# A change to a kernel

A Trainium2 kernel in raw Bass. Each change is traced through the code before it is run; then its result is given, and at the end why.

## The inputs

From the reference program:

~~~python
D_MODEL = 1024
BATCH = 1
SEQ = 256
DEPTH = 1
GRID_W = 64
CTX_LEN = 256
N_HEADS = 8
N_KV_HEADS = 2
HEAD_DIM = 128
ROPE_THETA = 10000.0
Q_BLOCK = 128
CONV_DIM = 512
CONV_WIDTH = 31
FFN_DIM = 2816
FFN_CONV_WIDTH = 3
EPS = 1e-6
Q_DIM = N_HEADS * HEAD_DIM
KV_DIM = N_KV_HEADS * HEAD_DIM
IN_DIM = Q_DIM + 2 * KV_DIM + 2 * CONV_DIM + 2 * D_MODEL
SPLITS = (Q_DIM, Q_DIM + KV_DIM, Q_DIM + 2 * KV_DIM, Q_DIM + 2 * KV_DIM + 2 * CONV_DIM)
CHUNK = 64
HEAD_DIM_2 = 64
H_SB = 8
H_CH = 8
W_SB = H_SB * HEAD_DIM_2
W_CH = H_CH * HEAD_DIM_2
MIX_WIDTH = W_SB + W_CH
LOOKBACK = 8
BAND = (LOOKBACK + 1) * CHUNK
REL_CLIP = 128
D_FF = 2816
PLE_DIM = 256
NEG_INF = -1e30
_drawn_inputs = setup_inputs
def setup_inputs(seed=0):
    out = dict(first_inputs(seed))
    for name, value in second_inputs(seed + 1).items():
        if name != "x":
            out[name + "_2"] = value
    return out
def setup_inputs(seed=0):
    import zlib
    import numpy as np
    out = dict(_drawn_inputs(seed))
    spreads = {}
    factors = {'ctx': 3.254,
     'norm1_g': 8.0,
     'q_norm_g': 8.0,
     'k_norm_g': 8.0,
     'conv_dw_b': 6.132,
     'conv_ln_g': 23.648,
     'conv_ln_b': 23.872,
     'norm2_g': 6.739,
     'ffn_dw_b': 8.0,
     'rel_bias_2': 7.431,
     'g_ffn2_pre_2': 2.803,
     'g_ffn2_post_2': 4.09,
     'g_ple_post_2': 3.073}
    for name, (base, spread) in spreads.items():
        noise = np.random.default_rng([zlib.crc32(name.encode()), seed]).standard_normal(out[name].shape)
        drawn = base * np.exp(spread * noise) if base else spread * noise
        out[name] = __import__('jax').numpy.asarray(drawn.astype(out[name].dtype))
    for name, factor in factors.items():
        out[name] = (out[name] * factor).astype(out[name].dtype)
    return out
~~~

## The kernel

This version passes the check below. Parts that the changes do not touch are left out, as marked.

~~~python
from contextlib import ExitStack
import numpy as np
import concourse.bass as bass
from concourse import mybir
P = 128
D = 1024
KD = D // P
T = 256
TT = T // P
HD = 128
NH = 8
NKV = 2
# ... lines 13 to 17 left out
KF = F // P
# ... lines 19 to 23 left out
CH = 2048
NR = 4
# ... lines 26 to 37 left out
for _name, _rows in VROWS:
# ... lines 39 to 48 left out
for _h in range(NH):
# ... lines 50 to 53 left out
    if _h == 6:
        STAGES.append(("ln_bc", 0, 1))
    _turn = []
    for _ in range(MOD_PER_HEAD[_h]):
        _block, _k = MOD_BLOCKS[1 + len(MOD_AT) // KD], len(MOD_AT) % KD
        MOD_AT.append((_h, _block, _k))
        _turn.append((f"{_block}.{_k}", 1, int(_k == KD - 1)))
    _big = (f"g{_h + 1}", 1, 1) if _h + 1 < NH else ("convout0", 1, 2)
    STAGES += [_big] + _turn if _h == 4 else _turn + [_big]
    if _h == 5:
        STAGES.append(("ln_var", 0, 1))
# ... lines 65 to 68 left out
STAGES += [("wout", 4, 4), ("up0", 22, 22), ("down0", 11, 4), ("up1", 22, 22), ("down1", 11, 4)]
STAGES += [("qa", 2, 2), ("ka", 2, 2), ("va", 2, 2), ("qb", 2, 2), ("stick0", 0, 1), ("kb", 2, 2),
           ("vb", 2, 2), ("stick1", 0, 1), ("band0", 0, 1), ("band1", 0, 1), ("wout2", 4, 4),
           ("up2", 22, 22), ("proj", 1, 0), ("down2", 11, 4), ("gate", 4, 4)]
STREAM = [(_name, _j) for _name, _nc, _ in STAGES for _j in range(_nc)]
_ahead = ["g1", "g2"] + [f"g{_h}" for _h in range(3, NH)] + ["convout0", "convout1", "attnout0"]
_at = STREAM.index(("g0", 0)) + 1
STREAM = [_c for _c in STREAM if _c[0] not in _ahead and not _c[0].startswith("mod")]
_heads = [(_name, 0) for _name in _ahead[:2]]
# ... lines 78 to 80 left out
POS = {_chunk: _c for _c, _chunk in enumerate(STREAM)}
SPLIT, ACC, BANK = {}, {}, []
_s = _free = 0
for _name, _nc, _na in STAGES:
    SPLIT[_name], ACC[_name] = _s, len(BANK)
# ... lines 86 to 92 stand in the diff
    for _ in range(_na):
        BANK.append(_free)
        _free = (_free + 1) % _banks
N_SPLIT = _s
MOD_DONE = {_block: max(_h for _h, _b, _ in MOD_AT if _b == _block) for _block in MOD_BLOCKS[1:]}
MOD_N = {"modB": KD + 1, "modC": KD + 2}
# ... lines 99 to 109 stand in the diff
        _per = _nc // _runs
        if _name == "proj":
            _u += 1
            USED.append(("chunk_used", _u))
        elif _name in TOKEN_STAGES:
            if _j % _per == _per - 1:
                USED.append(("acc_ready", ACC[_name] + _na // _runs * (_j // _per + 1)))
            else:
                _u += 1
                USED.append(("chunk_used", _u))
        else:
            USED.append(("acc_ready", ACC[_name] + _na // _nc * (_j + 1)))
# ... lines 122 to 126 left out
for _name in MOD_BLOCKS[1:]:
    FREED[MOD_ACC[_name]] = ("mod_out", MOD_N[_name])
_freed("q", "q_norm", 1)
_freed("kv", "q_norm", 5)
# ... lines 131 to 148 left out
for _n, _name in enumerate(("down1", "wout2", "down2")):
    _freed(_name, "f_y", 4 * _n + 1)
for _n, _name in enumerate(("qa", "ka", "qb", "kb")):
# ... lines 152 to 158 left out
for _name in ("wout", "down0", "down1", "wout2", "down2", "gate"):
# ... lines 160 to 167 left out
SOURCE = {"q": [wide("w_in", 2 * r) for r in range(4)],
          "kv": [deep("w_in", 4 * r, NH * HD) for r in range(2)],
          "u": [square("w_in", U0 + CD * h + 256 * j) for j in range(2) for h in range(2)],
          "wout": [wide("w_out", 2 * r) for r in range(4)],
          "qa": [square("w_in_2", 256 * j) for j in range(2)],
          "ka": [square("w_in_2", W2 + 256 * j) for j in range(2)],
          "va": [deep("w_in_2", 4 * r, 2 * W2) for r in range(2)],
          "qb": [square("w_in_2", 3 * W2 + 256 * j) for j in range(2)],
          "kb": [square("w_in_2", 4 * W2 + 256 * j) for j in range(2)],
          "vb": [deep("w_in_2", 4 * r, 5 * W2) for r in range(2)],
          "wout2": [wide("w_out_2", 2 * r) for r in range(4)],
          "proj": [wide("w_ple_proj_2", 0)],
          "gate": [wide("w_ple_gate_2", 2 * r) for r in range(4)]}
# ... lines 181 to 184 left out
for _b, _name in enumerate(MOD_BLOCKS[1:]):
    for _k in range(KD):
        SOURCE[f"{_name}.{_k}"] = [("w_mod", _k, 1, (_b + 1) * MB * MW, MB * MW)]
for _j in range(4):
    SOURCE[f"attnout{_j}"] = [square("w_attn_out", 256 * _j)]
for _n, (_gate, _up) in enumerate(((("w_up", 0), ("w_up", F)), (("w_ffn1_gate_2", 0), ("w_ffn1_up_2", 0)),
                                   (("w_ffn2_gate_2", 0), ("w_ffn2_up_2", 0)))):
    SOURCE[f"up{_n}"] = [square(w, c0 + 256 * _j) for _j in range(NPAIR) for w, c0 in (_gate, _up)]
# ... lines 193 to 199 stand in the diff
sc_ready nm_ready p_exp p_rec p_scaled pt_ps pt_done a_hi a_lo g_raw g_sig yb_done ya_done mg_full mg_hi mg_lo
diag g1b_done g2b_ps g2b_done res_y res1 res2 cv_act cv_dve glu_act h_full h_hi h_lo
fin_ss fin_ri fin_x f_ss f_ri f_y f_x fgain
qk2 v2 z_ps z_abs z_exp z_ln sp_raw sp_ready arg_ready a_raw a_ready stick_o
b_ps b_z b_exp b_tps b_t band_o mx_ss mx_ri mx_scaled
p_ps pt_hi pt_lo pw_done gate_s e_y out_y out_x dve_chain pool_chain out_done""".split()
def build(nc, a):
    ctx = ExitStack()
    with ctx:
        def sb(name, shape, dt=F32, where=ctx):
            return where.enter_context(nc.sbuf_tensor(name, shape, dt))
        raw = [sb(f"raw{i}", [P, CH]) for i in range(NR)]
        whi = [sb(f"whi{i}", [P, CH], F32R) for i in range(NR)]
        wlo = [sb(f"wlo{i}", [P, CH], F32R) for i in range(NR)]
        X = sb("X", [P, TT, D])
        XN = sb("XN", [P, TT, D])
        FULL = sb("FULL", [P, KD, T])
        xhi = sb("x_hi", [P, KD, T], F32R)
        xlo = sb("x_lo", [P, KD, T], F32R)
        consts = sb("consts", [P, C_END])
        vt = sb("vt", [P, 3, P])
        sct = sb("sct", [P, KD, 32])
        modv = sb("modv", [P, 16, 2])
        mod2 = sb("mod2", [P, 32])
        gainA = sb("gainA", [P, 3, KD])
# ... lines 225 to 263 left out
        acc = ctx.enter_context(nc.psum_tensor("acc", [P, NR, 512], F32))
# ... lines 265 to 267 left out
        landed = [ctx.enter_context(nc.semaphore(f"landed{i}")) for i in range(NR)]
# ... lines 269 to 278 left out
        def accb(i):
            return acc[:, BANK[i], :]
# ... lines 281 to 283 left out
        full2 = FULL[:, :, :].rearrange("p a b -> p (a b)")
        xn2 = XN[:, :, :].rearrange("p a b -> p (a b)")
        stream = a["stream"]
        kind = []
        mods = 0
        for name, j in STREAM:
# ... lines 290 to 295 stand in the diff
            else:
                kind.append(("lo_done", SPLIT[name] + j + 1))
        conv = XN[:, 1, :].rearrange("p (k n) -> p k n", k=KC)
        block = ctx.enter_context(nc.Block())
        @block.sync
        def _(sp):
            def slot_free(c):
                if c >= NR:
                    sem, value = kind[c - NR]
                    sp.wait_ge(s[sem], value)
            def ring(c):
                slot_free(c)
                sp.dma_start(raw[c % NR][:, :], stream[c, :, :]).then_inc(landed[c % NR], 16)
            def first_block(k):
                if k >= 4:
                    sp.wait_ge(s["moda_ps"], k - 3)
# ... lines 312 to 316 left out
            ring(POS["q", 0])
            first_block(1)
            first_block(2)
            ring(POS["q", 1])
            first_block(3)
            first_block(4)
            ring(POS["q", 2])
            first_block(5)
            first_block(6)
            ring(POS["q", 3])
# ... lines 327 to 331 left out
            for name, j in STREAM[POS["u", 2]:]:
# ... lines 333 to 338 left out
                def pair_load(j, q):
                    sp.dma_start(raw[(c0 + q) % NR][:, :].rearrange("p (a n) -> p a n", a=1),
                                 stream[bass.ds(c0 + 2 * j + q % 2, 1), :, :].rearrange("a p n -> p a n"))\
                        .then_inc(landed[(c0 + q) % NR], 16)
# ... lines 343 to 345 left out
                with sp.Fori(1, 5) as m:
                    for q in range(4):
                        sp.wait_ge(s["lo_done"], SPLIT[name] + 4 * m + q - NR + 1)
# ... lines 349 to 359 left out
        def _(pool):
# ... lines 361 to 388 left out
            for w, gat, factor in ((0, HD, float(HD) ** -0.5), (2, 0, 1.0)):
# ... lines 390 to 398 left out
                if factor != 1.0:
                    pool.tensor_scalar(rope[:, w:w + 2, :], rope[:, w:w + 2, :], factor, None, ALU.mult)\
                        .then_inc(s["tables"], 1)
# ... lines 402 to 444 left out
            pool.wait_ge(s["acc_ready"], ACC["down1"] + 4)
# ... lines 446 to 471 left out
        def _(pe):
            def chunk_ready(n):
                pe.wait_ge(s["lo_done"], n + 1)
# ... lines 475 to 479 left out
            def product(out, xh, xl, wh, wl, x_stationary, start, stop):
                if x_stationary:
                    pe.matmul(out, xh, wh, start=start, stop=False)
                    pe.matmul(out, xh, wl, start=False, stop=False)
                    return pe.matmul(out, xl, wh, start=False, stop=stop)
                pe.matmul(out, wh, xh, start=start, stop=False)
                pe.matmul(out, wh, xl, start=False, stop=False)
                return pe.matmul(out, wl, xh, start=False, stop=stop)
# ... lines 488 to 497 left out
            def tiles_stage(si, i, xh=xhi, xl=xlo, kt=KD, banks=1, n=None):
                chunk_ready(si)
                for b in range(banks):
                    bank_free(i + b)
                    mm = feature_tiles(si, i + b, xh, xl, kt, b, n)
                    mm.then_inc(s["acc_ready"], 1)
            def token_stage(si0, i0, chunks, kt, nb, stats, total, k_ready=None, x_wait=None):
# ... lines 505 to 508 left out
                def multiply(c, x, order):
                    w = [r[(si0 + c) % NR][:, :].rearrange("p (k n) -> p k n", k=kt) for r in (whi, wlo)]
                    xh, xl, t = stats[x]
                    for k, b in order:
# ... lines 513 to 518 left out
                        if kk == total - 1:
                            mm.then_inc(s["acc_ready"], 1)
# ... lines 521 to 526 left out
                for c in range(chunks - 2):
# ... lines 528 to 530 left out
                    mm.then_inc(s["chunk_used"], 1)
                ready(chunks - 2)
                for x in range(len(stats)):
                    tile_ready(x)
                    mm = multiply(chunks - 2, x, by_row)
                    if x == len(stats) - 1:
                        mm.then_inc(s["chunk_used"], 1)
# ... lines 538 to 540 left out
            def mod_chunk(block, k, c):
                i = MOD_ACC[block]
                pe.wait_ge(landed[c % NR], 16 * (c // NR + 1))
# ... lines 544 to 548 left out
                mm.then_inc(s["mod_used" if k < KD - 1 else "acc_ready"], 1)
# ... lines 550 to 563 left out
            def x_ready(n, b):
                pe.wait_ge(s["xlo"], 4 * (n - 1) + b + 1)
            x_tiles = [(xhi, xlo, 0), (xhi, xlo, 1)]
            def first_mod(k):
# ... lines 568 to 575 left out
                mm.then_inc(s["moda_ps"], 1)
# ... lines 577 to 583 left out
            def x_transposes(t):
                pe.wait_ge(s["xn_ready"], t + 1)
                for k in range(KD):
                    mm = pe.transpose(acc[:, k // 2, (k % 2) * T + t * P:(k % 2) * T + (t + 1) * P],
                                      XN[:, t, k * P:(k + 1) * P], ident)
# ... lines 589 to 608 stand in the diff
            first_mod(0)
            x_transposes(1)
            first_turn(0)
            first_mod(1)
            first_turn(1)
            for k in range(2, KD - 1):
# ... lines 615 to 617 left out
            first_mod(KD - 1)
            first_turn(KD - 1)
# ... lines 620 to 622 left out
            def rope_transposes(u):
                heads = 4 if u < 4 else 2
                pe.wait_ge(s["q_rot"], u + 1)
                if u >= 4:
                    pe.wait_ge(s["q_t"], u - 3)
                for h in range(heads):
# ... lines 629 to 634 stand in the diff
            pe.wait_ge(s["q_t"], 4)
            transpose_tokens(1, CTX)
            def before_tile(x):
                if x == 2:
                    x_ready(1, 3)
                elif x == 3:
                    rope_transposes(4)
                    rope_transposes(5)
            token_stage(SPLIT["kv"], ACC["kv"], 2, 4, 1, x_tiles + [(side_hi, side_lo, 0), (side_hi, side_lo, 1)], KD,
# ... lines 644 to 655 left out
            def prob_transposes(h):
                for t in range(TT):
# ... lines 658 to 660 left out
                    for k in range(4):
                        mm = pe.transpose(tp[:, 2 + t, k * P:(k + 1) * P], half(FULL, t)[:, k * P:(k + 1) * P], ident)
                    mm.then_inc(s["pt_ps"], 1)
            PT = FULL[:, 4:8, :]
            def values(h):
# ... lines 666 to 673 left out
                mm.then_inc(s["acc_ready"], 1)
            sq = QT[:, 0:4, :]
            def ln_mean():
# ... lines 677 to 681 left out
                mm.then_inc(s["acc_ready"], 1)
            def ln_var():
# ... lines 684 to 690 left out
                mm.then_inc(s["acc_ready"], 1)
            def ln_broadcast():
# ... lines 693 to 698 left out
                mm.then_inc(s["acc_ready"], 1)
# ... lines 700 to 733 left out
            for j in range(4):
                tiles_stage(SPLIT[f"attnout{j}"], ACC[f"attnout{j}"], side_hi, side_lo)
                if j == 1:
                    pe.wait_ge(s["diag"], 1)
                    for b in range(2):
                        bank_free(ACC["g1b"] + b)
                        pe.matmul(accb(ACC["g1b"] + b), negone, half(XN, 2 + b), start=True, stop=True)\
                            .then_inc(s["acc_ready"], 1)
            token_stage(SPLIT["wout"], ACC["wout"], 4, 2, 2, x_tiles, KD,
                        lambda c: pe.wait_ge(s["mg_lo"], c + 1))
            def ffn_up(n):
                si, i = SPLIT[f"up{n}"], ACC[f"up{n}"]
                def chunk(m, q, norm=None):
# ... lines 747 to 759 left out
                    mm.then_inc(s["acc_ready"], 1)
# ... lines 761 to 825 left out
            token_stage(SPLIT["va"], ACC["va"], 2, 4, 1, x_tiles, KD)
# ... lines 827 to 830 left out
            weigh_values(ACC["stick0"], lambda h: sp4[:, h, :], v2t[0], 0).then_inc(s["acc_ready"], 1)
# ... lines 832 to 834 left out
            token_stage(SPLIT["vb"], ACC["vb"], 2, 4, 1, x_tiles, KD)
            pe.wait_ge(s["a_ready"], 2)
            weigh_values(ACC["stick1"], lambda h: sp4[:, h, :], v2t[0], GH).then_inc(s["acc_ready"], 1)
# ... lines 838 to 852 left out
            def band_values(h):
# ... lines 854 to 862 left out
                if h % GH == GH - 1:
                    mm.then_inc(s["acc_ready"], 1)
# ... lines 865 to 881 left out
            token_stage(SPLIT["wout2"], ACC["wout2"], 4, 2, 2, x_tiles, KD, mixer_ready)
# ... lines 883 to 893 left out
            mm.then_inc(s["chunk_used"], 1)
# ... lines 895 to 903 left out
            def gate_products(t, b, c):
# ... lines 905 to 913 left out
                if c == 3:
                    mm.then_inc(s["acc_ready"], 1)
            gate_transposes(0)
            for c in range(4):
# ... lines 918 to 920 left out
                pe.wait_ge(s["xlo"], 4 * 6 + c + 1)
                for b in range(2):
                    gate_products(0, b, c)
            for b in range(2):
                for c in range(4):
                    if b == 0:
                        pe.wait_ge(s["xlo"], 4 * 7 + c + 1)
                    gate_products(1, b, c)
        @block.scalar
        def _(act):
            n_split = [0]
            def split(si_slot, raw_slot, landed_at, used):
                act.wait_ge(landed[raw_slot], landed_at)
                if used is not None:
                    act.wait_ge(s[used[0]], used[1])
                act.copy(whi[si_slot][:, :], raw[raw_slot][:, :]).then_inc(s["hi_done"], 1)
            chunk_of = [c for c, (what, _) in enumerate(kind) if what == "lo_done"]
            def splits_to(n):
                while n_split[0] < min(n, N_SPLIT):
                    si = n_split[0]
                    c = chunk_of[si]
                    split(si % NR, c % NR, 16 * (c // NR + 1), USED[si - NR] if si >= NR else None)
                    n_split[0] += 1
            def bank_ready(i):
                act.wait_ge(s["acc_ready"], i + 1)
            def x_hi(n, gain, shift, dst, banks=range(4)):
                for b in banks:
                    act.wait_ge(s["xt_ps"], 4 * n + b + 1)
                    if gain is None:
                        ins = act.copy(dst[:, 2 * b:2 * b + 2, :], tp[:, b, :].rearrange("p (k n) -> p k n", k=2))
                    else:
                        for k in (2 * b, 2 * b + 1):
                            ins = act.activation(dst[:, k, :], tp[:, b, (k % 2) * T:(k % 2 + 1) * T], ACT.Identity,
                                                 scale=gain[:, k:k + 1], bias=0.0 if shift is None else shift(k))
                    ins.then_inc(s["xhi"], 1)
            act.dma_start(consts[:, 0:C_FIRST], a["consts"][:, 0:C_FIRST]).then_inc(s["const_in"], 16)
            act.wait_ge(s["vec_in"], 16)
            act.wait_ge(s["sct_zero"], 1)
            act.activation(sct[:, :, 0], vec("c", 8), ACT.Silu)
            act.activation(sct[:, :, 1], vec("c_ctx", 8), ACT.Silu).then_inc(s["silu_c"], 1)
            for t in range(TT):
                act.wait_ge(s[f"x_in{t}"], 16)
                act.activation(XN[:, t, :], X[:, t, :], ACT.Square, scale=float(D) ** -0.5,
                               accum_out=ss[:, t:t + 1]).then_inc(s["ss_ready"], 1)
# ... lines 965 to 988 stand in the diff
                    act.activation(junk[:, :, :].rearrange("p a b -> p (a b)"), CTX[:, t, :], ACT.Square, scale=float(D) ** -0.5,
                                   accum_out=ss[:, t:t + 1]).then_inc(s["ss_ready"], 1)
                for t in range(TT):
                    act.wait_ge(s["ri_ready"], TT + t + 1)
                    act.activation(CTX[:, t, :], CTX[:, t, :], ACT.Identity, scale=ri[:, t:t + 1])\
                        .then_inc(s["xn_ready"], 1)
            def unit_squares(u, i, heads, v_tile):
                bank_ready(i)
                if u:
                    act.wait_ge(s["q_ss"], u)
                if v_tile is not None:
                    act.copy(V[:, v_tile, :], accb(i)[:, NKV * HD:2 * NKV * HD]).then_inc(s["v_done"], 1)
# ... lines 1001 to 1003 left out
                for h in range(heads):
                    ins = act.activation(junk[:, h * HD:(h + 1) * HD], accb(i)[:, h * HD:(h + 1) * HD],
                                         ACT.Square, accum_out=qss[:, 4 * u + h:4 * u + h + 1])
                ins.then_inc(s["q_ss"], 1)
            def unit_out(u):
# ... lines 1009 to 1013 left out
                else:
                    t = (u - 4 + 2) % 4
                    dst = KT[:, :, t * P:(t + 1) * P]
                    ps = tp[:, u % 4, 0:NKV * P].rearrange("p (h n) -> p h n", h=NKV)
# ... lines 1018 to 1024 stand in the diff
                if j == 1:
                    splits_to(SPLIT["kv"] + 2)
                bank_ready(ACC["u"] + 2 * j + 1)
                act.activation(half(XN, j), accb(ACC["u"] + 2 * j + 1), ACT.Sigmoid)\
                    .then_inc(s["glu_sig"], 1)
                if j == 0:
                    splits_to(SPLIT["kv"] + 1)
                    context_norm()
            splits_to(SPLIT["g0"] + 1)
            x_hi(1, gainA[:, 1, :], lambda k: modv[:, k, 1:2], side_hi)
            splits_to(SPLIT["g0"] + 2)
            for u in range(4, 7):
                unit_squares(u, ACC["kv"] + u - 4, NKV, (u - 4 + 2) % 4)
            unit_out(4)
            unit_out(5)
            unit_squares(7, ACC["kv"] + 3, NKV, 1)
            unit_out(6)
            unit_out(7)
            def pv_hi(h):
                bank_ready(ACC[f"pv{h}"])
                act.copy(side_hi[:, h, :], accb(ACC[f"pv{h}"])[:, 0:T]).then_inc(s["a_hi"], 1)
            def g_out(h):
                bank_ready(ACC[f"g{h}"])
                act.copy(G[:, 2 * h:2 * h + 2, :], accb(ACC[f"g{h}"]).rearrange("p (q n) -> p q n", q=2))\
                    .then_inc(s["g_raw"], 1)
            PT = FULL[:, 4:8, :]
            for h in range(NH):
                for t in range(TT):
# ... lines 1053 to 1055 left out
                    act.activation(half(FULL, t), tp[:, t, :], ACT.Exp, bias=nmax[:, t:t + 1],
# ... lines 1057 to 1069 left out
                if h == 6:
                    act.wait_ge(s["ln_n"], 1)
                    for k in range(KC):
                        ins = act.activation(QT[:, k, :], conv[:, k, :], ACT.Silu, scale=vec("conv_ln_g", 1, k),
                                             bias=vec("conv_ln_b", 1, k))
                    ins.then_inc(s["ln_y"], 1)
                    act.wait_ge(s["ln_y"], 1)
                    act.copy(cvt_hi[:, :, :], QT[:, 0:4, :]).then_inc(s["ln_hi"], 1)
# ... lines 1078 to 1090 left out
            for j in range(4):
                splits_to(SPLIT["attnout0"] + 4 + j)
                act.wait_ge(s["mg_full"], j + 1)
                act.copy(xhi[:, 2 * j:2 * j + 2, :], FULL[:, 2 * j:2 * j + 2, :]).then_inc(s["mg_hi"], 1)
                if j == 1:
                    act.wait_ge(s["ln_lo"], 1)
                    for b in range(2):
                        bank_ready(ACC["g1b"] + b)
                        act.copy(bc[:, 0, b * 512:(b + 1) * 512], accb(ACC["g1b"] + b)).then_inc(s["g1b_done"], 1)
# ... lines 1100 to 1103 left out
            def ffn_up(n):
# ... lines 1105 to 1109 left out
                def pair(m, q, more):
                    j = 2 * m + q
                    g = i + 2 * q
                    act.wait_ge(s["acc_ready"], g + 4 * m + 1)
                    if n == 0:
                        for o in range(2):
                            w = 2 * j + o
                            act.activation(half(XN, q)[:, o * T:(o + 1) * T], accb(g)[:, o * T:(o + 1) * T],
                                           ACT.Identity, scale=vt[:, 2, bass.ds(KF + w, 1)],
                                           bias=vt[:, 2, bass.ds(3 * KF + w, 1)]).then_inc(s["cv_act"], 1)
# ... lines 1120 to 1123 left out
                    else:
                        act.activation(half(XN, 2 + q), accb(g), ACT.Silu).then_inc(s["glu_act"], 1)
# ... lines 1126 to 1130 left out
                    act.copy(hhi[:, bass.ds(2 * j, 2), :],
                             half(FULL, q).rearrange("p (o n) -> p o n", o=2)).then_inc(s["h_hi"], 1)
# ... lines 1133 to 1139 left out
            for b in range(2):
                act.wait_ge(s["g2b_ps"], b + 1)
                act.copy(bc[:, 1, b * 512:(b + 1) * 512], tp[:, 1 + b, :]).then_inc(s["g2b_done"], 1)
# ... lines 1143 to 1160 left out
            def qk_out(w, name):
                for j in range(2):
                    bank_ready(ACC[name] + j)
                    act.activation(qk2t[w][:, 2 * j:2 * j + 2, :],
                                   accb(ACC[name] + j).rearrange("p (q n) -> p q n", q=2),
                                   ACT.Copy, scale=HD2 ** -0.5 if w % 2 == 0 else 1.0).then_inc(s["qk2"], 1)
            ez = xn2[:, 0:GH * SC].rearrange("p (h n) -> p h n", h=GH)
            sp4 = full2[:, 0:GH * SC].rearrange("p (h n) -> p h n", h=GH)
            def stick_ln(g):
# ... lines 1170 to 1173 left out
                for h in range(GH):
                    act.activation(ez[:, h, :], ez[:, h, :], ACT.Exp, scale=-1.0).then_inc(s["z_exp"], 1)
                act.wait_ge(s["z_exp"], GH * (g + 1))
                for h in range(GH):
                    act.activation(ez[:, h, :], ez[:, h, :], ACT.Ln, bias=1.0).then_inc(s["z_ln"], 1)
# ... lines 1179 to 1182 left out
            def v_out(n, name):
                for t in range(TT):
                    bank_ready(ACC[name] + t)
                    act.copy(v2t[n][:, t, :], accb(ACC[name] + t)).then_inc(s["v2"], 1)
# ... lines 1187 to 1189 left out
            act.copy(phi[:, :, :], tp[:, 0, :].rearrange("p (k n) -> p k n", k=2)).then_inc(s["pt_hi"], 1)
# ... lines 1191 to 1207 left out
            def band_exp(h):
# ... lines 1209 to 1211 left out
                for t, (lo, hi) in enumerate(((0, P), (P, SC))):
                    ins = act.activation(bpt[:, h % 2, lo:hi], bz[:, h % 2, lo:hi], ACT.Exp,
                                         bias=bmax[:, 2 * h + t:2 * h + t + 1],
# ... lines 1215 to 1217 left out
            for h in range(H2):
# ... lines 1219 to 1221 left out
                act.copy(bt[:, h % 2, :], tp[:, 2 + h % 2, 0:SC]).then_inc(s["b_t"], 1)
# ... lines 1223 to 1232 left out
            def gate_hi(t):
                for b in range(4):
                    act.wait_ge(s["xt_ps"], 4 * (7 + t) + b + 1)
                    act.copy(xhi[:, 2 * b:2 * b + 2, t * P:(t + 1) * P],
                             tp[:, b, :].rearrange("p (k n) -> p k n", k=2)[:, :, t * P:(t + 1) * P])\
                        .then_inc(s["xhi"], 1)
# ... lines 1239 to 1241 left out
            for t in range(TT):
                for j in (2 * t, 2 * t + 1):
                    i = ACC["gate"] + j
                    bank_ready(i)
                    act.activation(half(XN, j), accb(i), ACT.Sigmoid).then_inc(s["gate_s"], 1)
                    act.wait_ge(s["e_y"], j + 1)
                    act.activation(MX[:, t, (j % 2) * 512:(j % 2 + 1) * 512], half(XN, j), ACT.Square,
                                   scale=float(D) ** -0.5, accum_out=fss2[:, j:j + 1]).then_inc(s["f_ss"], 1)
        @block.vector
        def _(dve):
            n_split, n_chain, n_shift = [0], [0], [0]
# ... lines 1253 to 1261 left out
            def splits_to(n):
                while n_split[0] < min(n, N_SPLIT):
                    si = n_split[0]
                    split(si % NR, chunk_of[si] % NR, si + 1)
                    n_split[0] += 1
            def bank_ready(i):
                dve.wait_ge(s["acc_ready"], i + 1)
# ... lines 1269 to 1279 left out
            def x_lo(n, gain, shift, dh, dl, banks=range(4)):
                for b in banks:
                    dve.wait_ge(s["xhi"], 4 * (n - 1) + b + 1)
                    if gain is None:
                        dve.tensor_tensor(dl[:, 2 * b:2 * b + 2, :], tp[:, b, :].rearrange("p (k n) -> p k n", k=2),
                                          dh[:, 2 * b:2 * b + 2, :], ALU.subtract).then_inc(s["xlo"], 1)
                        continue
                    dst = dl if shift is None else FULL
                    for k in (2 * b, 2 * b + 1):
                        ins = dve.scalar_tensor_tensor(dst[:, k, :], tp[:, b, (k % 2) * T:(k % 2 + 1) * T],
                                                       gain[:, k:k + 1], dh[:, k, :], ALU.mult, ALU.subtract)
                    if shift is not None:
                        ins.then_inc(s["shift_dve"], 1)
                        dve.wait_ge(s["shift_dve"], n_shift[0] + 1)
                        n_shift[0] += 1
                        for k in (2 * b, 2 * b + 1):
                            ins = dve.tensor_scalar(dl[:, k, :], FULL[:, k, :], shift(k), None, ALU.add)
                    ins.then_inc(s["xlo"], 1)
            dve.memset(sct[:, :, :], 0.0).then_inc(s["sct_zero"], 1)
            def mod_row(block):
                bank_ready(MOD_ACC[block])
                dve.tensor_copy(modrow[:, :], accb(MOD_ACC[block])).then_inc(s["mod_row"], 1)
            def mod_out(block):
# ... lines 1303 to 1305 left out
                bias = vec("b_mod", 16, 16 * n)
                dve.tensor_tensor(mod2[:, 16 * (n - 1):16 * n].rearrange("p (b q) -> p b q", b=MB),
                                  bias.rearrange("p (b q) -> p b q", b=MB), ps[:, :, :, 0], ALU.add)\
                    .then_inc(s["mod_out"], 1)
            def first_row(k):
                dve.wait_ge(s["moda_ps"], k + 1)
                dve.tensor_copy(modrow[:, (k % 2) * T:(k % 2 + 1) * T], tp[:, k % 2, 0:T]).then_inc(s["mod_row"], 1)
            def first_out(k):
                dve.wait_ge(s["mod_ps"], k + 1)
                by_part = modv[:, :, :].rearrange("p (q k) c -> p q k c", q=2)
                bias = vec("b_mod", 16).rearrange("p (q k c) -> p q k c", q=2, c=1)
                dve.tensor_tensor(by_part[:, :, k, :], bias[:, :, k, :].broadcast_to([P, 2, 2]),
                                  tp[:, 2, 4 * k:4 * k + 4].rearrange("p (q c) -> p q c", q=2), ALU.add)\
                    .then_inc(s["mod_out"], 1)
                dve.wait_ge(s["mod_out"], k + 1)
# ... lines 1321 to 1334 stand in the diff
                dve.tensor_copy(half(FULL, b), acc[:, b, :]).then_inc(s["xt_in"], 1)
            dve.wait_ge(s["vec_in"], 16)
# ... lines 1337 to 1368 stand in the diff
                def by_head(v):
                    return v.rearrange("p (h d) -> p h d", h=heads)
                def table(r):
                    return rope[:, r:r + 1, t * HD:(t + 1) * HD].broadcast_to([P, heads, HD])
# ... lines 1373 to 1378 left out
                dve.tensor_tensor(by_head(qn), by_head(accb(i)[:, 0:w]), r, ALU.mult).then_inc(s["q_norm"], 1)
# ... lines 1380 to 1382 left out
                if kind_ is None:
                    g_ = rope[:, 4:5, 0:HD].broadcast_to([P, heads, HD])
                    dve.tensor_tensor(by_head(t1), by_head(qn), g_, ALU.mult).then_inc(s["q_rot"], 1)
                    return
                dve.tensor_tensor(by_head(t1), by_head(qn), table(kind_), ALU.mult)
                for h in range(heads):
                    ins = dve.tensor_tensor(
                        t2[:, h * HD:(h + 1) * HD].rearrange("p (i two) -> p i two", two=2),
                        qn[:, h * HD:(h + 1) * HD].rearrange("p (i two) -> p i two", two=2)[:, :, ::-1],
                        rope[:, kind_ + 1, t * HD:(t + 1) * HD].rearrange("p (i two) -> p i two", two=2), ALU.mult)
                chain(ins)
                dve.tensor_tensor(t1, t1, t2, ALU.add).then_inc(s["q_rot"], 1)
# ... lines 1395 to 1401 stand in the diff
                    pair, i, k = n // (2 * TAPS), n % (2 * TAPS) // 2, n % 2
                    k += 2 * pair
                    at = conv[:, k, :]
                    w = vt[:, 1, KC * i + k:KC * i + k + 1]
                    if i == 0:
                        dve.wait_ge(s["conv_in"], pair + 1)
                        dve.tensor_scalar(at, conv_x[:, k, 0:T], w, vec("conv_dw_b", 1, k), ALU.mult, ALU.add)\
                            .then_inc(s["conv_dve"], 1)
                    else:
                        dve.wait_ge(s["conv_dve"], n - 1)
                        dve.scalar_tensor_tensor(at, conv_x[:, k, i:i + T], w, at, ALU.mult, ALU.add)\
                            .then_inc(s["conv_dve"], 1)
                n_tap[0] = min(n_tap[0] + count, TAPS * KC)
            for j in range(2):
                dve.wait_ge(s["glu_sig"], j + 1)
                dve.tensor_tensor(conv_x[:, 2 * j:2 * j + 2, PAD:PAD + T],
                                  accb(ACC["u"] + 2 * j).rearrange("p (q n) -> p q n", q=2),
                                  half(XN, j).rearrange("p (q n) -> p q n", q=2), ALU.mult)\
                    .then_inc(s["conv_in"], 1)
                splits_to(SPLIT["kv"] + j + 1)
# ... lines 1422 to 1424 left out
            x_lo(1, gainA[:, 1, :], lambda k: modv[:, k, 1:2], side_hi, side_lo)
            splits_to(SPLIT["g0"] + 2)
            for u in range(4, 8):
                unit(u, ACC["kv"] + u - 4, NKV, u % 2, 2 if u < 6 else None)
                conv_taps((2, 7, 8, 12)[u - 4])
            def pv_lo(h):
                i = ACC[f"pv{h}"]
                dve.wait_ge(s["a_hi"], h + 1)
                dve.tensor_tensor(side_lo[:, h, :], acc[:, BANK[i], 0:T], side_hi[:, h, :], ALU.subtract)\
# ... lines 1434 to 1441 left out
            for h in range(NH):
# ... lines 1443 to 1469 left out
                if h == 5:
                    bank_ready(ACC["ln_var"])
                    dve.tensor_copy(lnv, accb(ACC["ln_var"])[:, 0:TT]).then_inc(s["ln_ve"], 1)
# ... lines 1473 to 1481 left out
            def branch_b(j):
# ... lines 1483 to 1486 left out
                dve.tensor_tensor(v, accb(i).rearrange("p (q n) -> p q n", q=2), v, ALU.mult).then_inc(s["yb_done"], 1)
# ... lines 1488 to 1493 left out
            dve.wait_ge(s["mod_out"], MOD_N["modC"])
# ... lines 1495 to 1498 left out
            for j in range(4):
# ... lines 1500 to 1503 left out
                dve.tensor_tensor(v, accb(i).rearrange("p (q n) -> p q n", q=2), v, ALU.mult).then_inc(s["ya_done"], 1)
# ... lines 1505 to 1510 left out
                dve.tensor_tensor(xlo[:, 2 * j:2 * j + 2, :], FULL[:, 2 * j:2 * j + 2, :], xhi[:, 2 * j:2 * j + 2, :],
                                  ALU.subtract).then_inc(s["mg_lo"], 1)
            dve.wait_ge(s["mod_out"], MOD_N["modC"])
            chain(dve.scalar_tensor_tensor(gainA[:, 2, :], mod2[:, 16:24], 1.0, vec("norm2_g", 8), ALU.add, ALU.mult))
            splits_to(SPLIT["wout"] + 4)
            def residual(name, t, gate, first, sem):
                for b in range(2):
                    i = ACC[name] + 2 * t + b
                    bank_ready(i)
                    dve.tensor_tensor(XN[:, t, b * 512:(b + 1) * 512], accb(i), bc[:, gate, b * 512:(b + 1) * 512],
                                      ALU.mult).then_inc(s["res_y"], 1)
                dve.wait_ge(s["res_y"], first + 2 * t + 2)
                dve.tensor_tensor(X[:, t, :], X[:, t, :], XN[:, t, :], ALU.add).then_inc(s[sem], 1)
# ... lines 1524 to 1530 left out
            def ffn_up(n):
# ... lines 1532 to 1536 left out
                def pair(m, q, more):
# ... lines 1538 to 1554 left out
                    dve.wait_ge(s["acc_ready"], u + 4 * m + 1)
                    dve.tensor_tensor(half(FULL, q), accb(u), half(XN, 2 + q), ALU.mult).then_inc(s["h_full"], 1)
# ... lines 1557 to 1559 left out
                    dve.tensor_tensor(hlo[:, bass.ds(2 * j, 2), :], half(FULL, q).rearrange("p (o n) -> p o n", o=2),
                                      hhi[:, bass.ds(2 * j, 2), :], ALU.subtract).then_inc(s["h_lo"], 1)
# ... lines 1562 to 1659 left out
            def group_scale(i, sem):
                for t in range(TT):
                    dve.wait_ge(s["mx_ri"], 2 * i + t + 1)
                    at = MX[:, t, i * W2:(i + 1) * W2]
                    dve.tensor_scalar(at, at, mri[:, 2 * i + t:2 * i + t + 1], None, ALU.mult).then_inc(s[sem], 1)
# ... lines 1665 to 1693 left out
            dve.wait_ge(s["chunk_used"], USED[SPLIT["proj"]][1])
            dve.wait_ge(s["h_lo"], 3 * NPAIR)
            for q in range(4):
                dve.tensor_copy(half(FULL, q), tp[:, q, :]).then_inc(s["pw_done"], 1)
            splits_to(SPLIT["gate"] + 2)
            def gate_lo(t):
                for b in range(4):
                    dve.wait_ge(s["xhi"], 4 * (6 + t) + b + 1)
                    at = slice(t * P, (t + 1) * P)
                    dve.tensor_tensor(xlo[:, 2 * b:2 * b + 2, at],
                                      tp[:, b, :].rearrange("p (k n) -> p k n", k=2)[:, :, at],
                                      xhi[:, 2 * b:2 * b + 2, at], ALU.subtract).then_inc(s["xlo"], 1)
# ... lines 1706 to 1712 left out
            for j in range(2 * TT):
                t, at = j // 2, slice(j % 2 * 512, (j % 2 + 1) * 512)
                dve.wait_ge(s["gate_s"], j + 1)
                dve.tensor_tensor(half(XN, j), half(XN, j), half(FULL, j), ALU.mult).then_inc(s["e_y"], 1)
                dve.wait_ge(s["e_y"], j + 1)
                dve.tensor_tensor(half(FULL, j), half(XN, j), bc[:, 1, at], ALU.mult).then_inc(s["out_y"], 1)
# ... lines 1719 to 1721 left out
                for b in range(2):
                    at = slice(b * 512, (b + 1) * 512)
                    dve.wait_ge(s["out_y"], 2 * t + b + 1)
                    dve.scalar_tensor_tensor(X[:, t, at], half(FULL, 2 * t + b), fri[:, t:t + 1], X[:, t, at],
                                             ALU.mult, ALU.add).then_inc(s["out_x"], 1)
# ... lines 1727 to 1793 left out
~~~

## The check

Each version is built for the chip and then run in the instruction-level simulator with its race detector on. The run must end, and the outputs must be finite and agree with the reference within bounds. A version can fail by a data race, a semaphore race, a deadlock, NaN or inf, wrong values, a read of memory that it has not written, or a refusal by the build. The simulator fills memory that was never written with NaN and refuses most reads of bytes that still belong to an earlier tile.

## Change 1, to the kernel above

~~~diff
--- before.py
+++ after.py
@@ -86,7 +86,8 @@
     if _name.startswith("mod"):
         BANK += [MOD_BANK] * _na
         continue
-    _s += _nc
+    if _name != "q":
+        _s += _nc
     if _name == "g0" or _name == "attnout0":
         _free = 0
     _banks = 3 if _name in ROTATE3 else NR
@@ -99,11 +100,11 @@
 MOD_ACC = {"modB": ACC[f"modB.{KD - 1}"], "modC": ACC[f"modC.{KD - 1}"]}
 def before_in_bank(i):
     return next((n for n in range(i - 1, -1, -1) if BANK[n] == BANK[i]), None)
-TOKEN_STAGES = ("q", "kv", "wout", "down0", "down1", "va", "vb", "wout2", "down2", "gate")
+TOKEN_STAGES = ("kv", "wout", "down0", "down1", "va", "vb", "wout2", "down2", "gate")
 USED = []
 _u = 0
 for _name, _nc, _na in STAGES:
-    if _name.startswith("mod"):
+    if _name.startswith("mod") or _name == "q":
         continue
     _runs = 1
     for _j in range(_nc):
@@ -193,7 +194,7 @@
 for _n, _name in enumerate(("w_down", "w_ffn1_down_2", "w_ffn2_down_2")):
     SOURCE[f"down{_n}"] = [wide(_name, 2 * r) for r in range(11)]
 SEMS = """hi_done lo_done mod_used mod_row mod_ps chunk_used acc_ready const_in rest_in vec_in x_in0 x_in1 ctx_in p_in gain_in table_in
-sct_zero silu_c moda_ps xt_in x0_hi x0_lo mod_out affine1 tables
+sct_zero silu_c moda_ps xt_in x0 q_used x0_hi x0_lo mod_out affine1 tables
 ss_ready ri_ready xn_ready xt_ps shift_dve xhi xlo
 q_ss v_done q_ri q_norm q_rot q_tps q_t
 glu_sig conv_in conv_dve ln_c ln_sq ln_ve ln_r ln_diag ln_n ln_y ln_hi ln_lo
@@ -290,6 +291,8 @@
             block, _, k = name.partition(".")
             if block in MOD_BLOCKS and int(k) == KD - 1:
                 kind.append(("acc_ready", MOD_ACC[block] + 1))
+            elif name == "q":
+                kind.append(("q_used", j + 1) if j < 3 else ("acc_ready", ACC["q"] + 4))
             elif block in MOD_BLOCKS:
                 mods += 1
                 kind.append(("mod_used", mods))
@@ -589,20 +592,17 @@
                     if t == TT - 1 and k % 2:
                         mm.then_inc(s["xt_ps"], 1)
             def q_tile(k):
-                chunk_ready(SPLIT["q"] + k // 2)
-                pe.wait_ge(s["x0_lo"], k + 1)
-                if k == 0:
-                    pe.wait_ge(s["xt_in"], 4)
-                w = [r[(SPLIT["q"] + k // 2) % NR][:, :].rearrange("p (k n) -> p k n", k=2) for r in (whi, wlo)]
+                pe.wait_ge(landed[POS["q", k // 2] % NR], 16 * (POS["q", k // 2] // NR + 1))
+                pe.wait_ge(s["x0"], k + 1)
+                w = raw[POS["q", k // 2] % NR][:, :].rearrange("p (k n) -> p k n", k=2)
                 for b in range(2):
                     for t in range(TT):
-                        mm = product(accb(ACC["q"] + 2 * b + t), xhi[:, k, t * P:(t + 1) * P],
-                                     xlo[:, k, t * P:(t + 1) * P], w[0][:, k % 2, b * 512:(b + 1) * 512],
-                                     w[1][:, k % 2, b * 512:(b + 1) * 512], True, k == 0, k == KD - 1)
+                        mm = pe.matmul(accb(ACC["q"] + 2 * b + t), FULL[:, k, t * P:(t + 1) * P],
+                                       w[:, k % 2, b * 512:(b + 1) * 512], start=(k == 0), stop=(k == KD - 1))
                         if k == KD - 1:
                             mm.then_inc(s["acc_ready"], 1)
                 if k % 2 and k < KD - 1:
-                    mm.then_inc(s["chunk_used"], 1)
+                    mm.then_inc(s["q_used"], 1)
             pe.wait_ge(s["const_in"], 16)
             pe.wait_ge(s["silu_c"], 1)
             x_transposes(0)
@@ -629,6 +629,7 @@
                     mm = pe.transpose(tp[:, u % 4, h * P:(h + 1) * P], half(FULL, 2 * (u % 2))[:, h * P:(h + 1) * P], ident)
                 mm.then_inc(s["q_tps"], 1)
             pe.wait_ge(s["rest_in"], 16)
+            pe.wait_ge(s["x0_lo"], 4)
             for j in range(4):
                 tiles_stage(SPLIT["u"] + j, ACC["u"] + j)
                 rope_transposes(j)
@@ -965,24 +966,21 @@
             for t in range(TT):
                 act.wait_ge(s["ri_ready"], t + 1)
                 act.activation(XN[:, t, :], X[:, t, :], ACT.Identity, scale=ri[:, t:t + 1]).then_inc(s["xn_ready"], 1)
-            def first_hi(k):
+            def first_x(k):
                 act.wait_ge(s["affine1"], k + 1)
-                act.activation(xhi[:, k, :], FULL[:, k, :], ACT.Identity, scale=gainA[:, 0, k:k + 1],
-                               bias=modv[:, k, 0:1]).then_inc(s["x0_hi"], 1)
+                act.activation(FULL[:, k, :], FULL[:, k, :], ACT.Identity, scale=gainA[:, 0, k:k + 1],
+                               bias=modv[:, k, 0:1]).then_inc(s["x0"], 1)
+            def first_hi(b):
+                act.wait_ge(s["x0"], 2 * b + 2)
+                act.copy(xhi[:, 2 * b:2 * b + 2, :], FULL[:, 2 * b:2 * b + 2, :]).then_inc(s["x0_hi"], 1)
             act.wait_ge(s["xt_in"], 4)
-            first_hi(0)
-            splits_to(1)
-            first_hi(1)
-            first_hi(2)
-            splits_to(2)
-            first_hi(3)
-            first_hi(4)
-            splits_to(3)
-            first_hi(5)
-            first_hi(6)
-            splits_to(4)
-            first_hi(7)
-            splits_to(SPLIT["u"] + 1)
+            for k in range(KD):
+                first_x(k)
+                if k == 5:
+                    splits_to(SPLIT["u"] + 1)
+                if k % 2:
+                    first_hi(k // 2)
+            splits_to(SPLIT["u"] + 2)
             def context_norm():
                 act.wait_ge(s["ctx_in"], 16)
                 for t, junk in enumerate((cvt_hi, cvt_lo)):
@@ -1018,7 +1016,7 @@
                 act.copy(dst, ps).then_inc(s["q_t"], 1)
             for u in range(4):
                 unit_squares(u, ACC["q"] + u, 4, None)
-                splits_to(SPLIT["u"] + min(u + 2, 4))
+                splits_to(SPLIT["u"] + min(u + 3, 4))
             for j in range(2):
                 unit_out(2 * j)
                 unit_out(2 * j + 1)
@@ -1321,14 +1319,10 @@
                 dve.scalar_tensor_tensor(gainA[:, 0:2, k], modv[:, 8 + k, :], 1.0,
                                          vec("norm1_g", 1, k).broadcast_to([P, 2]), ALU.add, ALU.mult)\
                     .then_inc(s["affine1"], 1)
-            def first_lo(k):
-                dve.wait_ge(s["x0_hi"], k + 1)
-                dve.wait_ge(s["affine1"], k + 1)
-                dve.scalar_tensor_tensor(FULL[:, k, :], FULL[:, k, :], gainA[:, 0, k:k + 1], xhi[:, k, :], ALU.mult,
-                                         ALU.subtract).then_inc(s["shift_dve"], 1)
-                n_shift[0] += 1
-                dve.wait_ge(s["shift_dve"], n_shift[0])
-                dve.tensor_scalar(xlo[:, k, :], FULL[:, k, :], modv[:, k, 0:1], None, ALU.add).then_inc(s["x0_lo"], 1)
+            def first_lo(b):
+                dve.wait_ge(s["x0_hi"], b + 1)
+                dve.tensor_tensor(xlo[:, 2 * b:2 * b + 2, :], FULL[:, 2 * b:2 * b + 2, :], xhi[:, 2 * b:2 * b + 2, :],
+                                  ALU.subtract).then_inc(s["x0_lo"], 1)
             first_row(0)
             for b in range(4):
                 dve.wait_ge(s["xt_ps"], b + 1)
@@ -1337,32 +1331,25 @@
             dve.wait_ge(s["xt_in"], 4)
             first_out(0)
             first_row(1)
-            first_lo(0)
             first_out(1)
-            splits_to(1)
-            first_lo(1)
             first_row(2)
             first_out(2)
             first_row(3)
-            first_lo(2)
-            splits_to(2)
+            first_lo(0)
             first_out(3)
             first_row(4)
-            first_lo(3)
             first_out(4)
             first_row(5)
-            first_lo(4)
-            splits_to(3)
+            first_lo(1)
             first_out(5)
             first_row(6)
-            first_lo(5)
             first_out(6)
-            splits_to(4)
             first_row(7)
-            first_lo(6)
             first_out(7)
-            first_lo(7)
             splits_to(SPLIT["u"] + 1)
+            first_lo(2)
+            first_lo(3)
+            splits_to(SPLIT["u"] + 2)
             def unit(u, i, heads, t, kind_):
                 w = heads * HD
                 qn, t1, t2 = (half(FULL, x)[:, 0:w] for x in (1, 2 * (u % 2), 3))
@@ -1395,7 +1382,7 @@
             dve.wait_ge(s["tables"], 1)
             for u in range(4):
                 unit(u, ACC["q"] + u, 4, u % 2, 0)
-                splits_to(SPLIT["u"] + min(u + 2, 4))
+                splits_to(SPLIT["u"] + min(u + 3, 4))
             n_tap = [0]
             def conv_taps(count):
                 for n in range(n_tap[0], min(n_tap[0] + count, TAPS * KC)):
~~~

### Trace

1. The diff, in order.
 - `_s += _nc` is skipped for "q": `SPLIT["u"]` becomes 0, and slots `si` shift down by 4.
 - `TOKEN_STAGES` and `USED` lose "q": the `chunk_used` numbering drops q's three increments.
 - `SEMS` gains `x0` and `q_used`.
 - `kind` for q: `q_used` 1, 2, 3, then `acc_ready` at `ACC["q"] + 4`.
 - PE `q_tile`: one fp32 matmul on `FULL` and `raw` replaces three on xhi/xlo and whi/wlo. Its `lo_done`, `x0_lo` and `xt_in` waits go.
 - PE, before the u tiles: a wait for `x0_lo` 4.
 - ACT: `first_x` rewrites `FULL[:, k, :]` in place; `first_hi(b)` copies pairs to xhi; splits move.
 - DVE: `first_lo(b)` works on pairs, without gain, shift or `n_shift`; splits move.
 - Both: the split target inside the q units rises to `min(u + 3, 4)`.

2. Are the new matmul operands legal? `raw` and `FULL` are made by `sb` with default F32, as the fp32 transposes use `XN`. Stationary is `FULL[:, k, t*P:(t+1)*P]`, 128 x 128; moving is 512 columns; the output is one 2 KiB bank. `raw` is [128, 2048], viewed as k=2 by n=1024, so `b*512:(b+1)*512` stays inside. Banks 2b+t are 0..3, with `start` at k=0 only. The operands are legal, and the sum over k is the same product.

3. Do the split numbers still fit? The printed stream starts q0..q3 at positions 0..3 and u0..u3 at 4..7. `chunk_of` is built from entries marked `lo_done`; q no longer has these, so si 0 maps to chunk 4. `split(0, 0, 32, None)` waits for landed[0] = 32, the second fill of raw[0]. `lo_done` for u0 is now `SPLIT + 0 + 1 = 1`. `USED` skips q exactly as `N_SPLIT` does, so `USED[si - NR]` at si 4 names u0's entry. `chunk_used` from q is removed on PE as well as in the count. These agree.

4. May a raw slot be refilled under the PE? u0's load waits `q_used` 1, incremented by the last matmul of `q_tile(1)`; u1 waits 2 (`q_tile(3)`), u2 waits 3 (`q_tile(5)`). u3 waits `acc_ready` at `ACC["q"] + 4`, reached on the last matmul of k=7. Matmuls complete in program order, so each increment covers the reads before it. The slots are protected.

5. Which waits went from `q_tile(0)`? `xt_in` 4 protected the transposed x in acc banks 0..3. Now `x0` >= 1 is reached only after ACT's `act.wait_ge(s["xt_in"], 4)`, and `first_x(0)` follows it. DVE's four copies out of acc therefore precede the first q write. That removed wait has a substitute.

6. Does the prologue still move? DVE `first_lo(0)` follows `first_row(3)` and needs `x0_hi` 1, thus `x0` 2 and `affine1` 2, the latter supplied by `first_out(1)` earlier on DVE. `first_lo(1)` needs `affine1` 4, supplied by `first_out(3)`. At k=5 ACT splits u0, whose load needs `q_used` 1, thus `x0` 2 only. DVE's `splits_to(SPLIT["u"] + 1)` comes before `first_lo(2)`, and needs `hi_done` 1, which ACT produces before `first_hi(2)`. Then `first_lo(3)` needs `x0` 8, and `affine1` 8 came from `first_out(7)`. The PE loop for k=2..6 is partly left out, as are some SP loads; the printed waits form no cycle.

7. Are xhi and xlo ready for u? `x0_lo` 4 implies all four `first_lo`, each behind its `x0_hi`. `first_hi(b)` waits for `x0` at 2b+2 on its own engine, as the in-place result needs. `first_lo` no longer touches `n_shift`, while `x_lo(1, ...)` waits for `n_shift[0] + 1`; both counter and semaphore now start from 0 there, and match.

8. `FULL` has a new reader, the PE, up to the end of q. Who writes it next? `half(FULL, b)` receives `acc[:, b, :]`, which holds k=2b and 2b+1, so half 3 is `FULL[:, 6:8, :]`. DVE `unit(0)` takes `qn, t1, t2` from `(1, 2 * (u % 2), 3)`: halves 1, 0 and 3. Formerly PE read xhi/xlo and these halves were free of it. Halves 0 and 1 are k=0..3, read before any `acc_ready` of q, hence finished. Half 3 contains k=7.

9. What does `unit(0)` wait for? At k=7 the PE issues (b,t) = (0,0), (0,1), (1,0), (1,1), each with its own `acc_ready` increment. The first gives `ACC["q"] + 1`, enough for ACT's `bank_ready(ACC["q"])` in `unit_squares(0)`; its squares increment `q_ss` to 1. DVE normalises bank 0 into `qn`, writes t1, then for each head writes `t2[:, h*HD:(h+1)*HD]`. Heads 2 and 3 fall on columns 256:512 of half 3, exactly `FULL[:, 7, :]`. Matmul (0,1) still reads `FULL[:, 7, 128:256]`, (1,0) reads 0:128 and (1,1) reads 128:256. Nothing printed requires `acc_ready` 2, 3 or 4 of q before that write.

10. Could an indirect wait cover it? DVE before unit 0 does `first_lo(3)` (an ACT dependence only) and splits u0 and u1, whose loads need `q_used` 1 and 2. ACT before `unit_squares(0)` has the same splits. After unit 0's squares ACT splits u2, needing `q_used` 3, reached at k=5. Only u3's load waits for all of q, and DVE splits it after unit 1. `dve.wait_ge(s["tables"], 1)` concerns Pool's rope; where its input is loaded is left out. The lines of `unit` between the table helper and `q_norm`, and those after it, are also left out; nothing printed there names PE's last q banks.

11. Is time alone an order? Three fp32 matmuls of 512 columns remain while ACT does four squares and DVE several small operations. The margin is a matter of latency, and no semaphore separates the DVE write from the PE read.

12. Remaining: `unit(1)` also writes t2 in half 3 behind bank 1 only, leaving (1,0) and (1,1) exposed. ACT's `first_hi` reads of `FULL` are covered by `x0_hi` 4 in `first_lo(3)`.

13. Weighing: numbering, slots, banks and progress hold. The first fault expected is the write-after-read on `FULL[:, 7, :]`, DVE `t2` of `unit(0)` against the last three q matmuls. A left-out wait could close it, which keeps some doubt. The forecast is a data race.

Verdict before the run: it fails with a data race (chance of passing: 23 in 100).

### Result

The version failed with a data race.

~~~text
RaceCondition: Single-core race (core 0)
WRITE(FULL) without proper synchronization with prior op READ(FULL) which is PE instruction #127, but this WRITE is only synchronized with PE instructions through #125.
Prior Instruction I-821 :  PE Matmult out=[dt.float32@acc_set+1024:[[2048, 128], [1, 512]]] in=[dt.float32@raw3_set+1536:[[2048, 128], [1, 512]], dt.float32@FULL_set+1792:[[2048, 128], [1, 128]]] start_tensor_calc=False stop_tensor_calc=True tile_size=(128, 128) tile_position=(0, 0)  update:S[acc_ready]++1
Current Instruction I-6918 : DVE TensorTensor out=[dt.float32@FULL_set+1792:[[2048, 128], [1, 128]]] in=[dt.float32@FULL_set+769:[[2048, 128], [2, 64], [-1, 2]], dt.float32@G_set+2304:[[4096, 128], [1, 128]]] op=AluOpType.mult 
~~~

## Trying a fix

Steps 8 and 9 found this: DVE's head-2 write at `FULL_set+1792` is ordered only through PE #125, matmul (0,0); #127 is (1,0), still reading there. One wait for `acc_ready` `ACC["q"] + 4` before the q units also covers step 12's `unit(1)`.

~~~diff
--- before.py
+++ after.py
@@ -1381,4 +1381,5 @@
                 dve.tensor_tensor(t1, t1, t2, ALU.add).then_inc(s["q_rot"], 1)
             dve.wait_ge(s["tables"], 1)
+            dve.wait_ge(s["acc_ready"], ACC["q"] + 4)
             for u in range(4):
                 unit(u, ACC["q"] + u, 4, u % 2, 0)
~~~

The fourth q increment follows every PE read of `FULL` in q, so both writes of half 3 become ordered after them. The last q matmul needs only `x0` 8 and q3's load; `first_out(7)` already precedes the wait on DVE, so no cycle is visible. `acc_ready` counts stay unchanged. The remaining risk is a second fault in left-out lines, such as the buffer behind `junk` or a `first_mod` wait; a pass is likely. Chance of passing: 84 in 100.

The patched version passed the check.

The run confirms that the added wait removes the reported race and that nothing it hid fails the check; the patched version was not run on a chip. It cures the fault and keeps the whole change. The last q matmul also follows earlier PE work whose lines are partly left out, besides `x0` 8 and q3's load, so it is the run that shows that the wait closes no cycle. It gives up the overlap of `unit(0)`'s first DVE steps with the last three q matmuls; by the printed lines, a wait just before the `t2` writes would also serve and hold back less, but that was not run.

## Why change 1 failed

The deciding rule is that engines are ordered only by semaphores, as the Trainium skill's architecture overview states. Before the change the q matmuls read `xhi` and `xlo`, so DVE's scratch in `FULL` touched nothing of theirs. A chip is exposed too: DVE could overwrite the stationary operand before PE loads it. Whether the timing does so was not run.

The trace in hindsight. The forecast was right, with the right cause; steps 8 and 9 decided it and hold. Step 3 calls the stream printed, though the lines that build it are partly left out; step 6 rested on loads that are partly left out too, and step 10 left open a hidden wait inside `unit`. The message settles that last doubt. The second exposure, `unit(1)` in step 12, follows from the same code but was not reported; in the patched version the same wait removes it, since it stands before the loop.

To carry over. When a matmul is changed to read a buffer that another engine reuses as scratch, compare each scratch write with the last matmul that reads those columns, and check that the write is ordered after that matmul has completed, by a wait on its increment, on a later matmul's increment, or through another engine's waits. The increment of the first finished bank does not cover the matmuls issued after it.
